# A change to a kernel

A Trainium2 kernel in Tile for eight cores. Each change is traced through the code before it is run; then its result is given, and at the end why.

## The inputs

From the reference program:

~~~python
D_MODEL = 2048
BATCH = 1
SEQ = 512
DEPTH = 1
CHUNK = 64
MIX_WIDTH = D_MODEL
POOL_WIDTH = MIX_WIDTH // 2
POOL_WINDOWS = (2, 4, 8, 16)
POOL_GROUP = POOL_WIDTH // len(POOL_WINDOWS)
HGRN_WIDTH = MIX_WIDTH - POOL_WIDTH
HGRN_HEAD_DIM = 128
HGRN_HEADS = HGRN_WIDTH // HGRN_HEAD_DIM
IN_WIDTH = POOL_WIDTH + 4 * HGRN_WIDTH
D_FF = 4 * D_MODEL
EPS = 1e-6
kernel_name = "hybrid_pool_hgrn2_sandwich_block"
_drawn_inputs = setup_float32
def setup_float32(seed: int = 0) -> dict:
    key = jax.random.key(0)
    ks = jax.random.split(key, 16)
    f32 = jnp.float32
    nrm = lambda k, s, sc: jax.random.normal(k, s, f32) * sc
    gain = lambda k, s: 1.0 + 0.05 * jax.random.normal(k, s, f32)
    return {
        "x": jax.random.normal(ks[0], (BATCH, SEQ, D_MODEL), f32),
        "w_in": nrm(ks[1], (DEPTH, D_MODEL, IN_WIDTH), D_MODEL ** -0.5),
        "pool_w": nrm(ks[2], (DEPTH, len(POOL_WINDOWS), POOL_GROUP, POOL_GROUP), POOL_GROUP ** -0.5),
        "pool_b": nrm(ks[3], (DEPTH, len(POOL_WINDOWS), POOL_GROUP), 0.02),
        "pool_scale": gain(ks[4], (DEPTH, POOL_WIDTH)),
        "lb_logits": nrm(ks[5], (DEPTH + 1, HGRN_WIDTH), 0.5),
        "hgrn_norm_w": gain(ks[6], (DEPTH, HGRN_WIDTH)),
        "w_out": nrm(ks[7], (DEPTH, MIX_WIDTH, D_MODEL), MIX_WIDTH ** -0.5),
        "norm_mix_pre": gain(ks[8], (DEPTH, D_MODEL)),
        "norm_mix_post": gain(ks[9], (DEPTH, D_MODEL)),
        "norm_mlp_pre": gain(ks[10], (DEPTH, D_MODEL)),
        "norm_mlp_post": gain(ks[11], (DEPTH, D_MODEL)),
        "w_mlp_in": nrm(ks[12], (DEPTH, D_MODEL, D_FF), D_MODEL ** -0.5),
        "w_mlp_out": nrm(ks[13], (DEPTH, D_FF, D_MODEL), D_FF ** -0.5),
    }
def setup_float32(seed=0):
    import zlib
    import numpy as np
    out = dict(_drawn_inputs(seed))
    spreads = {}
    factors = {'pool_b': 5.34}
    for name, (base, spread) in spreads.items():
        noise = np.random.default_rng([zlib.crc32(name.encode()), seed]).standard_normal(out[name].shape)
        drawn = base * np.exp(spread * noise) if base else spread * noise
        out[name] = __import__('jax').numpy.asarray(drawn.astype(out[name].dtype))
    for name, factor in factors.items():
        out[name] = (out[name] * factor).astype(out[name].dtype)
    return out
def setup_inputs():
    return {k: jnp.asarray(v).astype(jnp.bfloat16) for k, v in setup_float32(0).items()}
~~~

## The kernel

This version passes the check below. Parts that the changes do not touch are left out, as marked.

~~~python
import numpy as np
import ml_dtypes
import concourse.bass as bass
from concourse import mybir
ALL = ("core_a", "core_b", "hbm")
GROUPS = [list(range(8))]
BF = mybir.dt.bfloat16
F32 = mybir.dt.float32
ACT = mybir.ActivationFunctionType
ALU = mybir.AluOpType
EPS = 1e-6
LN_EXP_SET = 6
def input_shard_spec():
    return {
        "x": (None, ALL, None),
        "pool_w": (None, ("core_a", "core_b"), None, "hbm"),
        "pool_b": (None, ("core_a", "core_b"), "hbm"),
        "pool_scale": (None, ALL),
        "lb_logits": (None, ALL),
        "hgrn_norm_w": (None, ALL),
        "w_out": (None, None, ALL),
        "norm_mix_post": (None, ALL),
# ... lines 23 to 38 left out
        first = ((d >= 0) & (d < w)) / cnt - (d == 0)
# ... lines 40 to 42 left out
def kernel(tc, ins, outs):
# ... lines 44 to 50 left out
    ET = mybir.EngineType
# ... lines 52 to 55 left out
    ):
        xrow = keep.tile([64, 2048], BF, name="xrow", tag="xrow")
        nc.scalar.dma_start(out=xrow[:], in_=ins["x"][0])
        vt0 = keep.tile([16, 128], BF, name="vt0")
# ... lines 60 to 63 left out
        ident_t = keep.tile([128, 128], BF, name="ident")
# ... lines 65 to 69 left out
        cons = keep.tile([128, 128], BF, name="cons")
        lbv = keep.tile([128, 2], BF, name="lbv")
        scr = keep.tile([1, 64], BF, name="scr")
        gates = [0]
        def gate(ap):
            n = gates[0]
            gates[0] += 1
            nc.sync.dma_start(out=scr[0:1, 4 * n : 4 * n + 4], in_=ap)
        win = keep.tile([128, 16, 640], BF, name="win", tag="win")
        wv = ins["w_in"][0].rearrange("(k p) (s c) -> p k s c", p=128, s=5)
        my = bass.ds(pid * 128, 128)
        F_, Q_, G_, U_, I_ = 0, 128, 256, 384, 512
        SEC = {F_: 2, Q_: 1, G_: 4, U_: 0, I_: 3}
        def load_win(dst, c):
            ks = slice(4 * c, 4 * c + 4)
            nc.sync.dma_start(out=win[:, ks, dst : dst + 128], in_=wv[:, ks, SEC[dst], my])
        xw = keep.tile([128, 16, 512], BF, name="xw")
        xtr = keep.tile([128, 8, 2, 64], BF, name="xtr")
        rrow = keep.tile([1, 2, 8, 64], BF, name="rrow")
        ra = [keep.tile([128, 2, 8, 256], BF, name=f"ra{h}") for h in range(2)]
        zr = [keep.tile([128, 2, 8, 256], BF, name=f"zr{h}") for h in range(2)]
        st = [keep.tile([8, 256], F32, name="st0"), keep.tile([8, 2, 256], BF, name="st1")]
        xst = [keep.tile([128, 8, 2], F32, name=f"xst{h}") for h in range(2)]
        fst = [keep.tile([128, 8, 1], F32, name=f"fst{i}") for i in range(4)]
        fresh = [keep.tile([128, 8, 2, 256], BF, name=f"fresh{i}") for i in range(4)]
        xwf = xw[:].rearrange("p a b -> p (a b)")
        pair = lambda ap: ap.rearrange("p (r n t) -> p r n t", r=8, n=2)
        raf = [t[:].rearrange("p a b c -> p (a b c)") for t in ra]
        ffr = [
            [pair(raf[0]), pair(xwf[:, 0:4096]), pair(xwf[:, 4096:8192]), fresh[0][:]],
# ... lines 100 to 103 left out
        ident32 = keep.tile([128, 128], F32, name="ident32")
        v.tensor_copy(out=ident32[:], in_=ident)
        one8 = keep.tile([8, 128], BF, name="one8")
        v.memset(one8[:], 1.0)
        one8f = keep.tile([8, 128], F32, name="one8f")
        v.memset(one8f[:], 1.0)
        eps_t = keep.tile([128, 1], F32, name="eps_t")
        v.memset(eps_t[:], EPS)
        def rsqrt(o, i, scale):
            s.activation(o, i, ACT.Ln, bias=eps_t[0 : i.shape[0]], scale=scale)
            s.activation(o, o, ACT.Exp, scale=-0.5)
        with tc.collective(
            replica_groups=GROUPS,
            shared_outs=[t[:] for t in (xw, xtr, rrow, *ra, *zr, *st, *xst, *fst, *fresh)],
            sems=41,
        ) as cc, tc.manual_schedule(engines={ET.PE, ET.Activation, ET.DVE, ET.Pool, ET.SP}):
            sems = list(cc.sems)
            def send(dst, src, pat, kind="repeat"):
                sem = sems.pop(0)
                inc = cc.remote_dma_broadcast_einops(dst, src, remote_sem=sem, **{kind: pat})
                cc.wait_inc(sem, inc, acquire=[dst])
            with tc.sbuf_pool(name="hg", bufs=1) as hg:
                T = lambda n, dt=F32, shape=(128, 512), **k: hg.tile(list(shape), dt, name=n, **k)
# ... lines 127 to 131 left out
                one = keep.tile([128, 1], BF, name="one")
                g.memset(one[:], 1.0)
                avg_t = keep.tile([128, 128], BF, name="avg_t")
# ... lines 135 to 142 left out
                xtl = keep.tile([128, 16, 64], BF, name="xtl", tag="xtl")
                xraw = keep.tile([128, 16, 64], BF, name="xraw", tag="xraw")
                praw = pss.tile([128, 16, 64], BF, name="praw", tag="ps")
                pv0 = pss.tile([128, 16], BF, name="pv0", tag="ps")
# ... lines 147 to 150 left out
                wpre = keep.tile([128, 16], F32, name="wpre")
                v.tensor_copy(out=wpre[:], in_=pv0[:])
                def gather_x(c):
                    send(
                        xw[:, 4 * c : 4 * c + 4, :].rearrange("p k (r t) -> p k r t", r=8),
                        xtl[:, 4 * c : 4 * c + 4, :],
                        "R p k t -> S p k R t",
                    )
# ... lines 159 to 167 left out
                warm = pacc.tile([128, 512], F32, name="warm", tag="acc")
                def warm_up(n):
                    for _ in range(n):
                        pe.matmul(warm[:], k128[:, 0, :], k128[:].rearrange("p a b -> p (a b)"), start=True, stop=True)
                warm_up(3)
                prow = pss.tile([1, 64], F32, name="prow", tag="ps")
                pe.transpose(prow[:], rr[:], ident32[0:64, 0:64])
                rhl = keep.tile([1, 2, 64], BF, name="rhl")
# ... lines 176 to 182 left out
                vt = keep.tile([7, 128], BF, name="vt")
# ... lines 184 to 195 left out
                nc.sync.dma_start(out=lbv[:], in_=ins["lb_logits"].rearrange("r p -> p r"))
                gate(rhl[0:1, 1, 0:4])
                for c in range(4):
                    load_win(Q_, c)
                for c in range(4):
                    load_win(U_, c)
                band = keep.tile([128, 384], BF, name="band")
                nc.sync.dma_start(out=band[:], in_=band_d[bass.ds(pid, 1)].rearrange("o p f -> (o p) f"))
                pw = keep.tile([128, 2, 128], BF, name="pw")
                nc.sync.dma_start(out=pw[:], in_=ins["pool_w"][0, 0].rearrange("(a p) c -> p a c", p=128))
                nc.sync.dma_start(out=cons[:], in_=cons_d[:, :])
                mask = cons[:]
                for c in range(4):
                    load_win(G_, c)
                for c in range(2):
                    load_win(I_, c)
                wo = keep.tile([128, 16, 256], BF, name="wo")
                wov = ins["w_out"][0].rearrange("(k p) c -> p k c", p=128)
                def load_wo(c):
                    nc.sync.dma_start(out=wo[:, 8 * c : 8 * c + 8], in_=wov[:, 8 * c : 8 * c + 8])
                k32 = T("k32", BF, (128, 4, 512), tag="k32")
                v.memset(k32[:], 0.0)
                lbl = T("lbl", F32, (128, 8))
                v.tensor_tensor(out=lbl[:, 2:3], in0=lbv[:, 0:1], in1=lbv[:, 1:2], op=ALU.max)
                v.tensor_scalar(out=lbl[:, 0:2], in0=lbv[:], scalar1=lbl[:, 2:3], scalar2=None, op0=ALU.subtract)
                s.activation(lbl[:, 3:5], lbl[:, 0:2], ACT.Exp)
                v.tensor_tensor(out=lbl[:, 5:6], in0=lbl[:, 3:4], in1=lbl[:, 4:5], op=ALU.add)
                s.activation(lbl[:, 6:7], lbl[:, 5:6], ACT.Ln)
                lb = T("lb_", F32, (128, 1))
                v.reciprocal(out=lb[:], in_=lbl[:, 5:6])
# ... lines 226 to 228 left out
                def project(dst, hooks={}):
                    p = pacc.tile([128, 512], F32, name=f"p{dst}", tag="acc")
                    for k in range(16):
                        pe.matmul(p[:], win[:, k, dst : dst + 128], xw[:, k, :], start=k == 0, stop=k == 15)
                        if k in hooks:
                            hooks[k]()
                    return p
                R = T("R")
                rc = keep.tile([128, 4], F32, name="rc")
                def row_factors():
                    rps = pacc.tile([128, 512], F32, name="rps", tag="acc")
                    flat = rrow[:].rearrange("p n r t -> p n (r t)")
                    for n in range(2):
                        pe.matmul(rps[:], one8[0:1, :], flat[:, n, :], start=n == 0, stop=n == 1)
                    s.copy(out=R[:], in_=rps[:])
                def column_factors():
                    rcp = pss.tile([128, 4], F32, name="rcp", tag="ps")
                    flat = rrow[:].rearrange("p n r t -> p n (r t)")
                    for i in range(4):
                        for n in range(2):
                            pe.matmul(rcp[:, i : i + 1], flat[:, n, 128 * i : 128 * i + 128], one8[0:1, 0:1], start=n == 0, stop=n == 1)
                    v.tensor_copy(out=rc[:], in_=rcp[:])
# ... lines 251 to 283 left out
                def gate_mm(h, ks=range(16)):
                    if 0 in ks:
                        pg[h] = pacc.tile([128, 256], F32, name="pg", tag="acc")
                    for k in ks:
                        pe.matmul(
                            pg[h][:], win[:, k, G_ : G_ + 128], xw[:, k, 256 * h : 256 * h + 256],
                            start=k == 0, stop=k == 15,
                        )
                def gate_in(h):
                    hs = slice(256 * h, 256 * h + 256)
                    v.tensor_tensor(out=zg[:, hs], in0=pg[h][:], in1=R[:, hs], op=ALU.mult)
                    v.tensor_scalar(out=zg[:, hs], in0=zg[:, hs], scalar1=-80.0, scalar2=None, op0=ALU.max)
                def sigmoid(h):
                    hs = slice(256 * h, 256 * h + 256)
                    s.activation(sg[:, hs], zg[:, hs], ACT.Exp, scale=-1.0)
                    s.activation(sg[:, hs], sg[:, hs], ACT.Ln, bias=1.0)
                    s.activation(sg[:, hs], sg[:, hs], ACT.Exp, scale=-1.0)
# ... lines 301 to 303 left out
                def project_nat(h, sec, cs_=range(4)):
                    if 0 in cs_:
                        ui[h, sec] = pacc.tile([128, 2, 128], F32, name="ui", tag="acc")
                    for c in cs_:
                        for k in range(4 * c, 4 * c + 4):
                            for j in range(2):
                                t0 = 256 * h + 128 * j
                                pe.matmul(
                                    ui[h, sec][:, j, :], xw[:, k, t0 : t0 + 128], win[:, k, sec : sec + 128],
                                    start=k == 0 and j == 0, stop=k == 15, skip_group_check=True,
                                )
                def scale_nat(h, sec, eng):
                    dst = uv[:, int(sec == I_), 2 * h : 2 * h + 2, :]
                    if eng is v:
                        v.tensor_tensor(
                            out=dst, in0=ui[h, sec][:],
                            in1=rc[:, 2 * h : 2 * h + 2].unsqueeze(2).to_broadcast([128, 2, 128]), op=ALU.mult,
                        )
                    else:
                        for j in range(2):
                            s.mul(out=dst[:, j, :], in_=ui[h, sec][:, j, :], mul=rc[:, 2 * h + j : 2 * h + j + 1])
                project_nat(0, U_)
                gate_mm(0, range(0, 7))
                og, sq, ds_, rn, ys, pn, po, pd, pps = ([None, None] for _ in range(9))
                def pool(h):
                    pd[h] = pss.tile([128, 256], F32, name="pd", tag="ps")
                    for j in range(2):
                        t = 2 * h + j
                        o = pd[h][:, 128 * j : 128 * j + 128]
                        pe.matmul(o, un[:, t, :], band[:, 0:128] if t else band[:, 256:384], start=True, stop=t == 0)
                        if t:
                            pe.matmul(o, un[:, t - 1, :], band[:, 128:256], start=False, stop=True)
                    ds_[h] = T("ds_", BF, (128, 256), bufs=2)
                    if h:
                        v.tensor_copy(out=ds_[h][:], in_=pd[h][:])
                    else:
                        s.copy(out=ds_[h][:], in_=pd[h][:])
                    send(rd[h], ds_[h][:], "R p t -> S p R t")
                def pool_mix(h):
                    pp = pss.tile([128, 256], F32, name="pp", tag="ps")
                    for a in range(2):
                        pe.matmul(pp[:], pw[:, a, :], rd[h][:, bass.ds(pid // 2 * 2 + a, 1), :], start=a == 0, stop=a == 1)
                    pps[h] = T("pps", BF, (128, 256), bufs=2)
                    v.tensor_scalar(out=pps[h][:], in0=pp[:], scalar1=pbias, scalar2=pscale, op0=ALU.add, op1=ALU.mult)
                    send(ra[h][:, 0], pps[h][:], "R p t -> S p R t")
                dd, ex, ql = {}, {}, {}
                def diff(L):
                    n, c = 512 // L, (7 if L == 16 else L // 2 - 1)
                    bv = b[:].rearrange("p (n l) -> p n l", l=L)
                    dd[L] = T(f"d{L}", F32, (128, n, L), tag="d16" if L == 16 else "dl", bufs=1 if L == 16 else 2)
                    (g if L == 16 else v).tensor_tensor(out=dd[L][:], in0=bv, in1=bv[:, :, c : c + 1].to_broadcast([128, n, L]), op=ALU.subtract)
                def exps(L):
                    n, hl, d = 512 // L, L // 2, dd[L]
                    ex[L] = T(f"ex{L}", BF, (128, n, L), tag="ex", bufs=3)
                    s.activation(ex[L][:, :, 0:hl], d[:, :, 0:hl], ACT.Exp, scale=-1.0)
                    s.activation(ex[L][:, :, hl:L], d[:, :, hl:L], ACT.Exp)
                def keys(L):
                    n, hl = 512 // L, L // 2
                    kv = kk[:].rearrange("p (n l) -> p n l", l=L)[:, :, 0:hl]
                    if L == 128:
                        g.tensor_tensor(out=k128[:, :, 0:64], in0=kv, in1=ex[L][:, :, 0:hl], op=ALU.mult)
                        return
                    per = 128 // L
                    kz = (k64 if L == 64 else k32)[:].rearrange("p t (a b) -> p t a b", b=L)
                    kz = kz[:, :, 0 : per * per : per + 1, 0:hl]
                    g.tensor_tensor(
                        out=kz,
                        in0=kv.rearrange("p (t a) l -> p t a l", t=4),
                        in1=ex[L][:, :, 0:hl].rearrange("p (t a) l -> p t a l", t=4),
                        op=ALU.mult,
                    )
                def queries(L):
                    n, hl = 512 // L, L // 2
                    qv = q[:].rearrange("p (n l) -> p n l", l=L)[:, :, hl:L]
                    if L == 128:
                        v.tensor_tensor(out=q128[:, :, 64:128], in0=qv, in1=ex[L][:, :, hl:L], op=ALU.mult)
                        return
                    ql[L] = T(f"ql{L}", BF, (128, n, hl))
                    v.tensor_tensor(out=ql[L][:], in0=qv, in1=ex[L][:, :, hl:L], op=ALU.mult)
# ... lines 383 to 397 left out
                exps(32)
                scale_nat(0, U_, v)
                v.tensor_tensor(out=q[:], in0=pq[:], in1=R[:], op=ALU.mult)
                pool(0)
                gate(ds_[0][0:1, 0:4])
                for c in range(2, 4):
                    load_win(I_, c)
                load_wo(0)
                gate_mm(0, range(7, 16))
                queries(128)
                queries(64)
                queries(32)
                gate_in(0)
                keys(128)
                keys(64)
                keys(32)
                df = dd[16][:].rearrange("p n l -> p (n l)")
                ekb = T("ekb", BF, tag="ex", bufs=3)
                eqb = T("eqb", BF)
                s.activation(ekb[:], df, ACT.Exp, scale=-1.0)
                s.activation(eqb[:], df, ACT.Exp)
                v.tensor_tensor(out=kb[:], in0=kk[:], in1=ekb[:], op=ALU.mult)
                v.tensor_tensor(out=qb[:], in0=q[:], in1=eqb[:], op=ALU.mult)
                def far_exps(h):
                    o, c_ = 256 * h, slice(256 + 128 * h, 384 + 128 * h)
                    s.activation(ek[:, c_], b[:, o : o + 128], ACT.Exp, bias=b[:, o + 127 : o + 128], scale=-1.0)
                    s.activation(eq[:, c_], b[:, o + 128 : o + 256], ACT.Exp, bias=nm[:, 2 * h : 2 * h + 1])
                def far(h):
                    o, c_ = 256 * h, slice(256 + 128 * h, 384 + 128 * h)
                    g.tensor_tensor(out=k256[:, h, :], in0=kk[:, o : o + 128], in1=ek[:, c_], op=ALU.mult)
                    v.tensor_tensor(out=q256[:, h, :], in0=q[:, o + 128 : o + 256], in1=eq[:, c_], op=ALU.mult)
                def far_half():
                    s.activation(ek[:, 0:256], b[:, 0:256], ACT.Exp, bias=b[:, 255:256], scale=-1.0)
                    s.activation(eq[:, 0:256], b[:, 256:512], ACT.Exp, bias=nm[:, 1:2])
                    g.tensor_tensor(out=k512[:], in0=kk[:, 0:256], in1=ek[:, 0:256], op=ALU.mult)
                    v.tensor_tensor(out=q512[:], in0=q[:, 256:512], in1=eq[:, 0:256], op=ALU.mult)
                far_exps(0)
                far(0)
                pv = pss.tile([128, 32], BF, name="pv", tag="ps")
                pe.transpose(pv[:, 0:7], vt[:], ident[0:7, 0:7])
                vc = keep.tile([128, 7], F32, name="vc")
                v.tensor_copy(out=vc[:], in_=pv[:, 0:7])
                hnw, pbias, pscale, wpost, wmpre = (
                    vc[:, voff[n]] for n in ("hnw", "pb", "ps", "wpost", "wmpre")
                )
                project_nat(0, I_, (0, 1))
                sc = pacc.tile([128, 4, 128], F32, name="sc", tag="acc")
                sb = pacc.tile([128, 4, 128], F32, name="sb", tag="acc")
                for t in range(4):
                    pe.matmul(sc[:, t, :], k128[:, t, :], q128[:, t, :], start=True, stop=False)
                    for a in range(2):
                        pe.matmul(
                            sc[:, t, 64 * a + 32 : 64 * a + 64], k64[:, t, 128 * a : 128 * a + 128],
                            ql[64][:, 2 * t + a, :], start=False, stop=False,
                        )
                    for a in range(4):
                        pe.matmul(
                            sc[:, t, 32 * a + 16 : 32 * a + 32], k32[:, t, 128 * a : 128 * a + 128],
                            ql[32][:, 4 * t + a, :], start=False, stop=a == 3,
                        )
                scs = T("scs", BF, (128, 4, 128))
                v.tensor_copy(out=scs[:], in_=sc[:])
                sigmoid(0)
                for t in range(4):
                    pe.matmul(sb[:, t, :], kb[:, 128 * t : 128 * t + 128], qb[:, 128 * t : 128 * t + 128], start=True, stop=True)
                sbs = T("sbs", BF, (128, 4, 128))
                v.tensor_tensor(out=sbs[:], in0=sb[:], in1=mask.unsqueeze(1).to_broadcast([128, 4, 128]), op=ALU.mult)
                s2s = T("s2s", BF, (128, 2, 128))
                def far_scores(h):
                    s2 = pss.tile([128, 128], F32, name="s2", tag="ps")
                    pe.matmul(s2[:], k256[:, h, :], q256[:, h, :], start=True, stop=True)
                    if h:
                        v.tensor_copy(out=s2s[:, h, :], in_=s2[:])
                    else:
                        s.copy(out=s2s[:, h, :], in_=s2[:])
                far_scores(0)
                gate_mm(1, range(0, 4))
                pool_mix(0)
                gate(pps[0][0:1, 0:4])
                load_wo(1)
                project_nat(0, I_, (2, 3))
                scale_nat(0, I_, v)
                gate_mm(1, range(4, 8))
                w12 = keep.tile([128, 2], F32, name="w12")
                g.tensor_tensor(out=w12[:], in0=wpost, in1=wmpre, op=ALU.mult)
                far_exps(1)
                PIECES = [(slice(0, 128), slice(128, 256)), (slice(0, 256),)]
                def attend(h):
                    po[h] = pss.tile([128, 256], F32, name="po", tag="ps")
                    for j in range(2):
                        t = 2 * h + j
                        o = po[h][:, 128 * j : 128 * j + 128]
                        terms = [(vv[:, t, :], scs[:, t, :]), (vv[:, t, :], sbs[:, t, :])]
                        if j:
                            terms.append((vv[:, t - 1, :], s2s[:, h, :]))
                        if h:
                            terms += [(vv[:, i, :], cs[:, i, 128 * j : 128 * j + 128]) for i in range(2)]
                        for n, (l, r) in enumerate(terms):
                            pe.matmul(o, l, r, start=n == 0, stop=n == len(terms) - 1)
                    og[h] = T("og", F32, (128, 256), bufs=2)
                    v.tensor_tensor(out=og[h][:], in0=po[h][:], in1=sg[:, 256 * h : 256 * h + 256], op=ALU.mult)
                    sq[h] = T("sq", BF, (128, 256), bufs=2)
                    s.activation(sq[h][:], og[h][:], ACT.Square)
                def norm(h):
                    pn[h] = pss.tile([128, 256], F32, name="pn", tag="ps")
                    pe.matmul(pn[h][:], avg, sq[h][:], start=True, stop=True)
                    rn[h] = T("rn", F32, (128, 256), bufs=2)
                    rsqrt(rn[h][:], pn[h][:], 1.0)
                    ys[h] = T("ys", BF, (128, 256), bufs=2)
                    for t_ in PIECES[h]:
                        v.scalar_tensor_tensor(out=ys[h][:, t_], in0=og[h][:, t_], scalar=hnw, in1=rn[h][:, t_], op0=ALU.mult, op1=ALU.mult)
                        send(ra[h][:, 1, :, t_], ys[h][:, t_], "R p t -> S p R t")
                w1v = ins["w_mlp_in"][0].rearrange("(r m p) c -> p m r c", p=128, m=2)
                w1a = keep.tile([128, 2, 8, 512], BF, name="w1a", tag="w1a")
                w1b = keep.tile([128, 2, 8, 512], BF, name="w1b", tag="win")
                def load_w1(gr, pieces):
                    for i in pieces:
                        m, r = i // 4, i % 4
                        nc.sync.dma_start(
                            out=(w1a, w1b)[gr][:, m, 2 * r : 2 * r + 2],
                            in_=w1v[:, m, 2 * r : 2 * r + 2, 512 * gr : 512 * gr + 512],
                        )
                attend(0)
                gate_mm(1, range(8, 14))
                norm(0)
                gate_mm(1, range(14, 16))
                project_nat(1, I_, (0, 1))
                send(
                    xtr[:], xraw[:].rearrange("p (s m) t -> p s m t", s=8),
                    "R p (S o) m t -> S p (R o) m t", kind="rearrange",
                )
                gate(ys[0][0:1, 128:132])
                load_w1(0, range(3))
                far(1)
# ... lines 532 to 534 left out
                def far_half_scores():
                    cp = pacc.tile([128, 2, 256], F32, name="cp", tag="acc")
                    for t in range(2):
                        pe.matmul(cp[:, t, :], k512[:, 128 * t : 128 * t + 128], q512[:], start=True, stop=True)
                    v.tensor_copy(out=cs[:], in_=cp[:])
                cs = T("cs", BF, (128, 2, 256))
                xw2 = {}
                xw2_t = keep.tile([128, 2, 2, 256], F32, name="xw2_t", tag="xrow")
                def scaled_x(h):
                    xw2[h] = xw2_t[:, h]
                    for m in range(2):
                        g.tensor_scalar(
                            out=xw2[h][:, m, :].rearrange("p (r t) -> p r t", r=4), in0=xtr[:, 4 * h : 4 * h + 4, m, :],
                            scalar1=wmpre[:, m : m + 1], scalar2=None, op0=ALU.mult,
                        )
                scaled_x(0)
                pm, sqm, sts = {}, {}, {}
                def outproj(h, m):
                    if m is None:
                        pm[h] = [pacc.tile([128, 256], F32, name=f"pm{i}", tag="acc") for i in range(2)]
                        sqm[h] = keep.tile([128, 2, 256], BF, name="sqm")
                        for i in range(2):
                            for k in range(8):
                                pe.matmul(
                                    pm[h][i][:], wo[:, k, 128 * i : 128 * i + 128], ra[h][:, 0, k, :],
                                    start=k == 0, stop=False, skip_group_check=True,
                                )
                        return
                    first = PIECES[h][0]
                    todo = [(m, t_) for t_ in PIECES[h] if h or t_.start]
                    if h == 0 and m == 0:
                        todo = [(0, first), (1, first)] + todo
                    for i, t_ in todo:
                        for k in range(8):
                            pe.matmul(
                                pm[h][i][:, t_], wo[:, 8 + k, 128 * i : 128 * i + 128], ra[h][:, 1, k, t_],
                                start=False, stop=k == 7, skip_group_check=True,
                            )
                    s.activation(sqm[h][:, m, :], pm[h][m][:], ACT.Square)
                def stat(h):
                    pst = pss.tile([1, 256], F32, name="pst", tag="ps")
                    for m in range(2):
                        pe.matmul(pst[:], one[:, 0:1], sqm[h][:, m, :], start=m == 0, stop=m == 1)
                    if h == 0:
                        sts[h] = keep.tile([1, 256], F32, name="sts0")
                        v.tensor_copy(out=sts[h][:], in_=pst[:])
                        send(st[h][:], sts[h][:], "R p t -> S (R p) t")
                        return
                    sts[h] = keep.tile([1, 2, 256], BF, name="sts")
                    s.copy(out=sts[h][:, 0, :], in_=pst[:])
                    v.tensor_tensor(out=sts[h][:, 1, :], in0=pst[:], in1=sts[h][:, 0, :], op=ALU.subtract)
                    send(st[h][:], sts[h][:], "R p n t -> S (R p) n t")
                outproj(0, None)
                project_nat(1, I_, (2,))
                outproj(0, 0)
                outproj(0, 1)
                project_nat(1, I_, (3,))
                stat(0)
                scale_nat(1, I_, v)
                gate(sts[0][0:1, 0:2].bitcast(BF))
                load_w1(0, range(3, 5))
                x2t, zs, tt = {}, {}, {}
                tt_t = keep.tile([128, 2, 2, 256], F32, name="tt_t", tag="tt")
                def residual(h):
                    pr = pss.tile([128, 256], F32, name="pr", tag="ps")
                    if h == 0:
                        pe.matmul(pr[:], one8f[:], st[h][:], start=True, stop=True)
                    else:
                        for n in range(2):
                            pe.matmul(pr[:], one8[:], st[h][:, n, :], start=n == 0, stop=n == 1)
                    r1 = keep.tile([128, 256], F32, name="r1")
                    rsqrt(r1[:], pr[:], 1.0 / 2048)
                    x2t[h] = keep.tile([128, 2, 256], F32, name=f"x2t{h}", tag="xraw" if h else "xtl")
                    zs[h] = keep.tile([128, 2, 256], BF, name="zs", tag="zs")
                    tt[h] = tt_t[:, h]
                    for m in range(2):
                        ts_ = PIECES[h] if m == 0 else PIECES[1]
                        for t_ in ts_:
                            v.tensor_tensor(out=tt[h][:, m, t_], in0=pm[h][m][:, t_], in1=r1[:, t_], op=ALU.mult)
                        for t_ in ts_:
                            v.scalar_tensor_tensor(
                                out=zs[h][:, m, t_], in0=tt[h][:, m, t_], scalar=w12[:, m : m + 1], in1=xw2[h][:, m, t_],
                                op0=ALU.mult, op1=ALU.add,
                            )
                            send(zr[h][:, m, :, t_], zs[h][:, m, t_], "R p t -> S p R t")
                def skip(h):
                    for m in range(2):
                        v.scalar_tensor_tensor(
                            out=x2t[h][:, m, :].rearrange("p (r t) -> p r t", r=4),
                            in0=tt[h][:, m, :].rearrange("p (r t) -> p r t", r=4), scalar=wpost[:, m : m + 1],
                            in1=xtr[:, 4 * h : 4 * h + 4, m, :], op0=ALU.mult, op1=ALU.add,
                        )
                far_scores(1)
                far_half_scores()
                project_nat(1, U_, (0, 1))
                residual(0)
                gate(zs[0][0:1, 1, 0:4])
                load_w1(0, range(5, 8))
                project_nat(1, U_, (2, 3))
                scale_nat(1, U_, s)
                scaled_x(1)
                pool(1)
                attend(1)
                def mlp1_mm(h, gr, hooks={}):
                    ps = [(pss if (h, gr, i) == (0, 1, 1) else pacc).tile([128, 2, 256], F32, name=f"m1_{i}", tag="ps" if (h, gr, i) == (0, 1, 1) else "acc") for i in range(2)]
                    w = (w1a, w1b)[gr]
                    for m in range(2):
                        for t_ in PIECES[1 if gr or m else h]:
                            for r in range(8):
                                for n in range(4):
                                    pe.matmul(
                                        ps[n // 2][:, n % 2, t_], w[:, m, r, 128 * n : 128 * n + 128], zr[h][:, m, r, t_],
                                        start=m == 0 and r == 0 and n % 2 == 0 and t_.start == 0, stop=m == 1 and r == 7,
                                        skip_group_check=True,
                                    )
                                kx = 8 * m + r
                                if kx in hooks and t_.stop == 256:
                                    hooks[kx]()
                    return ps
                def norm1():
                    norm(1)
                    skip(0)
                def pool1():
                    pool_mix(1)
                    gate(ys[1][0:1, 0:4])
                    load_w1(1, range(8))
                m1_00 = mlp1_mm(0, 0, {
                    1: norm1, 6: pool1, 12: lambda: outproj(1, None),
                    13: lambda: outproj(1, 0), 14: lambda: outproj(1, 1), 15: lambda: stat(1),
                })
            with tc.sbuf_pool(name="late", bufs=1) as late:
                L_ = lambda n, dt=F32, shape=(128, 256), **k: late.tile(list(shape), dt, name=n, **k)
                w2v = ins["w_mlp_out"][0].rearrange("(r n p) c -> p r n c", p=128, r=8)
                w2a = L_("w2a", BF, (128, 4, 8, 256))
                w2b = keep.tile([128, 4, 8, 256], BF, name="w2b", tag="w1a")
                rw_mlp = L_("rw_mlp", BF)
                x2 = L_("x2", F32, (128, 4, 256))
                a2 = L_("a2", F32, (128, 4))
                a4 = L_("a4", F32, (128, 4))
                lna2 = L_("lna2", F32, (128, 4))
                ss = {}
                def rows_a(h):
                    ss[h] = L_("ss", F32, (128, 2), bufs=2)
                    for j in range(2):
                        px = pss.tile([128, 256], F32, name="px", tag="ps")
                        for m in range(2):
                            pe.transpose(px[:, 128 * m : 128 * m + 128], x2t[h][:, m, 128 * j : 128 * j + 128], ident32[:])
                        v.tensor_copy(out=x2[:, 2 * h + j, :], in_=px[:])
                        jk = L_("jk", BF, (128, 256), bufs=2)
                        s.activation(jk[:], px[:], ACT.Square, accum_out=ss[h][:, j : j + 1])
                    send(xst[h][:], ss[h][:], "R p f -> S p R f")
                def rows_b(h):
                    sl = slice(2 * h, 2 * h + 2)
                    sm = L_("sm", F32, (128, 2), bufs=2)
                    v.tensor_reduce(out=sm[:], in_=xst[h][:].rearrange("p r f -> p f r"), axis=mybir.AxisListType.X, op=ALU.add)
                    v.tensor_scalar(out=sm[:], in0=sm[:], scalar1=1.0 / 2048, scalar2=EPS, op0=ALU.mult, op1=ALU.add)
                    v.reciprocal(out=a2[:, sl], in_=sm[:])
                    s.activation(lna2[:, sl], a2[:, sl], ACT.Ln)
                    v.tensor_tensor(out=a4[:, sl], in0=a2[:, sl], in1=a2[:, sl], op=ALU.mult)
                    v.tensor_scalar(out=a4[:, sl], in0=a4[:, sl], scalar1=1.0 / 2048, scalar2=None, op0=ALU.mult)
                fs = {}
                def mlp1_out(h, gr, ps):
                    for i in range(2):
                        rl_ = L_("relu", BF, (128, 2, 256), bufs=2)
                        s.activation(rl_[:], ps[i][:], ACT.Relu)
                        fs[h, gr, i] = L_("fs", BF, (128, 2, 256), bufs=2)
                        v.tensor_tensor(out=fs[h, gr, i][:], in0=rl_[:], in1=rl_[:], op=ALU.mult)
                        send(ffr[h][2 * gr + i], fs[h, gr, i][:], "R p n t -> S p R n t")
                def mlp1(h, gr, hooks={}):
                    mlp1_out(h, gr, mlp1_mm(h, gr, hooks))
                mlp1_out(0, 0, m1_00)
                def res1():
                    residual(1)
                    skip(1)
                    gate(zs[1][0:1, 1, 0:4])
# ... lines 710 to 720 left out
                for i in range(4):
                    h, j = i // 2, i % 2
                    p2 = pacc.tile([128, 256], F32, name="p2", tag="acc")
                    for n in range(8):
                        for r in range(8):
                            pe.matmul(
                                p2[:], ffr[h][n // 2][:, r, n % 2, 128 * j : 128 * j + 128],
                                (w2a if n < 4 else w2b)[:, n % 4, r, :],
                                start=n == 0 and r == 0, stop=n == 7 and r == 7,
                            )
                    ssf = L_("ssf", F32, (128, 1), bufs=2)
                    jk = L_("jk", BF, (128, 256), bufs=2)
                    s.activation(jk[:], p2[:], ACT.Square, accum_out=ssf[:])
                    send(fst[i][:], ssf[:], "R p f -> S p R f")
                    fw = L_("fw", F32, (128, 256), bufs=2)
                    v.tensor_tensor(out=fw[:], in0=p2[:], in1=rw_mlp[:], op=ALU.mult)
                    co = L_("co", F32, (128, 1), bufs=2)
                    v.tensor_reduce(out=co[:], in_=fst[i][:].rearrange("p r f -> p (r f)"), axis=mybir.AxisListType.X, op=ALU.add)
                    s.activation(co[:], co[:], ACT.Ln, bias=eps_t[:], scale=a4[:, i : i + 1])
                    s.activation(co[:], co[:], ACT.Exp, scale=-0.5, bias=lna2[:, i : i + 1])
                    fo = L_("fo", BF, (128, 256), bufs=2)
                    v.scalar_tensor_tensor(out=fo[:], in0=fw[:], scalar=co[:], in1=x2[:, i, :], op0=ALU.mult, op1=ALU.add)
                    n = 1 if i < 3 else 4
                    for c in range(n):
                        lo, hi = 128 // n * c, 128 // n * (c + 1)
                        send(fin[i][lo:hi], fo[lo:hi, :], "R p f -> S p R f")
                        (nc.scalar if c % 2 else nc.sync).dma_start(
                            out=out[0, 128 * i + lo : 128 * i + hi, :].rearrange("p (r c) -> p r c", r=8),
                            in_=fin[i][lo:hi],
                        )
~~~

## The check

Each version is built for the chip and then run in the instruction-level simulator with its race detector on. The run must end, and the outputs must be finite and agree with the reference within bounds. A version can fail by a data race, a semaphore race, a deadlock, NaN or inf, wrong values, a read of memory that it has not written, or a refusal by the build. The simulator fills memory that was never written with NaN and refuses most reads of bytes that still belong to an earlier tile. Tile gives a tile its slot at its first write; tiles of one tag take their slots in the order in which the code first writes them, while other ready work may be reordered; a deadlock over slots is found when the kernel is built. The race detector takes semaphore waits and drains, with what follows from them, as order. Queue order serves between TensorE's matmuls and transposes, except in the row-tile case below; on another engine it does not order a compute instruction's write after an earlier compute instruction's read, whatever the distance. It also counts as data races, when nothing orders them, two engines on one PSUM bank and 32-partition quadrant, reads included; two matmuls from different row tiles of one tiling mode into one bank and quadrant; and two Pool instructions in which different Q7 cores both read or both write the same 16 partitions, the cores being counted from each operand's start partition. A wait on an engine's compute instruction covers its earlier compute instructions. Most reads of SBUF or PSUM bytes last written under another tensor's name are refused, padding included.

## Change 1, to the kernel above

~~~diff
--- before.py
+++ after.py
@@ -88,7 +88,7 @@
         rrow = keep.tile([1, 2, 8, 64], BF, name="rrow")
         ra = [keep.tile([128, 2, 8, 256], BF, name=f"ra{h}") for h in range(2)]
         zr = [keep.tile([128, 2, 8, 256], BF, name=f"zr{h}") for h in range(2)]
-        st = [keep.tile([8, 256], F32, name="st0"), keep.tile([8, 2, 256], BF, name="st1")]
+        st = [keep.tile([8, 256], BF, name=f"st{h}") for h in range(2)]
         xst = [keep.tile([128, 8, 2], F32, name=f"xst{h}") for h in range(2)]
         fst = [keep.tile([128, 8, 1], F32, name=f"fst{i}") for i in range(4)]
         fresh = [keep.tile([128, 8, 2, 256], BF, name=f"fresh{i}") for i in range(4)]
@@ -105,8 +105,8 @@
         v.tensor_copy(out=ident32[:], in_=ident)
         one8 = keep.tile([8, 128], BF, name="one8")
         v.memset(one8[:], 1.0)
-        one8f = keep.tile([8, 128], F32, name="one8f")
-        v.memset(one8f[:], 1.0)
+        mean8 = keep.tile([8, 128], BF, name="mean8")
+        v.memset(mean8[:], 1.0 / 2048)
         eps_t = keep.tile([128, 1], F32, name="eps_t")
         v.memset(eps_t[:], EPS)
         def rsqrt(o, i, scale):
@@ -207,7 +207,7 @@
                 mask = cons[:]
                 for c in range(4):
                     load_win(G_, c)
-                for c in range(2):
+                for c in range(4):
                     load_win(I_, c)
                 wo = keep.tile([128, 16, 256], BF, name="wo")
                 wov = ins["w_out"][0].rearrange("(k p) c -> p k c", p=128)
@@ -338,6 +338,9 @@
                         v.tensor_copy(out=ds_[h][:], in_=pd[h][:])
                     else:
                         s.copy(out=ds_[h][:], in_=pd[h][:])
+                    if h:
+                        send_pool(h)
+                def send_pool(h):
                     send(rd[h], ds_[h][:], "R p t -> S p R t")
                 def pool_mix(h):
                     pp = pss.tile([128, 256], F32, name="pp", tag="ps")
@@ -400,8 +403,6 @@
                 v.tensor_tensor(out=q[:], in0=pq[:], in1=R[:], op=ALU.mult)
                 pool(0)
                 gate(ds_[0][0:1, 0:4])
-                for c in range(2, 4):
-                    load_win(I_, c)
                 load_wo(0)
                 gate_mm(0, range(7, 16))
                 queries(128)
@@ -411,6 +412,7 @@
                 keys(128)
                 keys(64)
                 keys(32)
+                send_pool(0)
                 df = dd[16][:].rearrange("p n l -> p (n l)")
                 ekb = T("ekb", BF, tag="ex", bufs=3)
                 eqb = T("eqb", BF)
@@ -440,7 +442,6 @@
                 hnw, pbias, pscale, wpost, wmpre = (
                     vc[:, voff[n]] for n in ("hnw", "pb", "ps", "wpost", "wmpre")
                 )
-                project_nat(0, I_, (0, 1))
                 sc = pacc.tile([128, 4, 128], F32, name="sc", tag="acc")
                 sb = pacc.tile([128, 4, 128], F32, name="sb", tag="acc")
                 for t in range(4):
@@ -471,13 +472,12 @@
                     else:
                         s.copy(out=s2s[:, h, :], in_=s2[:])
                 far_scores(0)
-                gate_mm(1, range(0, 4))
+                project_nat(0, I_)
+                scale_nat(0, I_, v)
+                gate_mm(1, range(0, 2))
                 pool_mix(0)
                 gate(pps[0][0:1, 0:4])
                 load_wo(1)
-                project_nat(0, I_, (2, 3))
-                scale_nat(0, I_, v)
-                gate_mm(1, range(4, 8))
                 w12 = keep.tile([128, 2], F32, name="w12")
                 g.tensor_tensor(out=w12[:], in0=wpost, in1=wmpre, op=ALU.mult)
                 far_exps(1)
@@ -518,10 +518,10 @@
                             in_=w1v[:, m, 2 * r : 2 * r + 2, 512 * gr : 512 * gr + 512],
                         )
                 attend(0)
-                gate_mm(1, range(8, 14))
+                gate_mm(1, range(2, 11))
                 norm(0)
-                gate_mm(1, range(14, 16))
-                project_nat(1, I_, (0, 1))
+                gate_mm(1, range(11, 16))
+                project_nat(1, I_, (0,))
                 send(
                     xtr[:], xraw[:].rearrange("p (s m) t -> p s m t", s=8),
                     "R p (S o) m t -> S p (R o) m t", kind="rearrange",
@@ -549,61 +549,42 @@
                         )
                 scaled_x(0)
                 pm, sqm, sts = {}, {}, {}
-                def outproj(h, m):
-                    if m is None:
+                def outproj(h, src, parts, first=False, last=False):
+                    if first:
                         pm[h] = [pacc.tile([128, 256], F32, name=f"pm{i}", tag="acc") for i in range(2)]
                         sqm[h] = keep.tile([128, 2, 256], BF, name="sqm")
-                        for i in range(2):
-                            for k in range(8):
-                                pe.matmul(
-                                    pm[h][i][:], wo[:, k, 128 * i : 128 * i + 128], ra[h][:, 0, k, :],
-                                    start=k == 0, stop=False, skip_group_check=True,
-                                )
-                        return
-                    first = PIECES[h][0]
-                    todo = [(m, t_) for t_ in PIECES[h] if h or t_.start]
-                    if h == 0 and m == 0:
-                        todo = [(0, first), (1, first)] + todo
-                    for i, t_ in todo:
+                    for i, t_ in parts:
                         for k in range(8):
                             pe.matmul(
-                                pm[h][i][:, t_], wo[:, 8 + k, 128 * i : 128 * i + 128], ra[h][:, 1, k, t_],
-                                start=False, stop=k == 7, skip_group_check=True,
+                                pm[h][i][:, t_], wo[:, 8 * src + k, 128 * i : 128 * i + 128], ra[h][:, src, k, t_],
+                                start=first and k == 0, stop=last and k == 7, skip_group_check=True,
                             )
-                    s.activation(sqm[h][:, m, :], pm[h][m][:], ACT.Square)
+                    if last:
+                        s.activation(sqm[h][:, i, :], pm[h][i][:], ACT.Square)
+                full = slice(0, 256)
                 def stat(h):
                     pst = pss.tile([1, 256], F32, name="pst", tag="ps")
                     for m in range(2):
                         pe.matmul(pst[:], one[:, 0:1], sqm[h][:, m, :], start=m == 0, stop=m == 1)
-                    if h == 0:
-                        sts[h] = keep.tile([1, 256], F32, name="sts0")
-                        v.tensor_copy(out=sts[h][:], in_=pst[:])
-                        send(st[h][:], sts[h][:], "R p t -> S (R p) t")
-                        return
-                    sts[h] = keep.tile([1, 2, 256], BF, name="sts")
-                    s.copy(out=sts[h][:, 0, :], in_=pst[:])
-                    v.tensor_tensor(out=sts[h][:, 1, :], in0=pst[:], in1=sts[h][:, 0, :], op=ALU.subtract)
-                    send(st[h][:], sts[h][:], "R p n t -> S (R p) n t")
-                outproj(0, None)
-                project_nat(1, I_, (2,))
-                outproj(0, 0)
-                outproj(0, 1)
-                project_nat(1, I_, (3,))
+                    sts[h] = keep.tile([1, 256], BF, name="sts")
+                    v.tensor_copy(out=sts[h][:], in_=pst[:])
+                    send(st[h][:], sts[h][:], "R p t -> S (R p) t")
+                outproj(0, 0, [(0, full), (1, full)], first=True)
+                pa, pb = PIECES[0]
+                outproj(0, 1, [(0, pa), (1, pa)])
+                outproj(0, 1, [(0, pb)], last=True)
+                outproj(0, 1, [(1, pb)], last=True)
+                project_nat(1, I_, (1,))
                 stat(0)
-                scale_nat(1, I_, v)
-                gate(sts[0][0:1, 0:2].bitcast(BF))
+                gate(sts[0][0:1, 0:4])
                 load_w1(0, range(3, 5))
                 x2t, zs, tt = {}, {}, {}
                 tt_t = keep.tile([128, 2, 2, 256], F32, name="tt_t", tag="tt")
                 def residual(h):
                     pr = pss.tile([128, 256], F32, name="pr", tag="ps")
-                    if h == 0:
-                        pe.matmul(pr[:], one8f[:], st[h][:], start=True, stop=True)
-                    else:
-                        for n in range(2):
-                            pe.matmul(pr[:], one8[:], st[h][:, n, :], start=n == 0, stop=n == 1)
+                    pe.matmul(pr[:], mean8[:], st[h][:], start=True, stop=True)
                     r1 = keep.tile([128, 256], F32, name="r1")
-                    rsqrt(r1[:], pr[:], 1.0 / 2048)
+                    rsqrt(r1[:], pr[:], 1.0)
                     x2t[h] = keep.tile([128, 2, 256], F32, name=f"x2t{h}", tag="xraw" if h else "xtl")
                     zs[h] = keep.tile([128, 2, 256], BF, name="zs", tag="zs")
                     tt[h] = tt_t[:, h]
@@ -626,11 +607,12 @@
                         )
                 far_scores(1)
                 far_half_scores()
-                project_nat(1, U_, (0, 1))
+                project_nat(1, I_, (2, 3))
+                scale_nat(1, I_, v)
                 residual(0)
                 gate(zs[0][0:1, 1, 0:4])
                 load_w1(0, range(5, 8))
-                project_nat(1, U_, (2, 3))
+                project_nat(1, U_)
                 scale_nat(1, U_, s)
                 scaled_x(1)
                 pool(1)
@@ -659,8 +641,8 @@
                     gate(ys[1][0:1, 0:4])
                     load_w1(1, range(8))
                 m1_00 = mlp1_mm(0, 0, {
-                    1: norm1, 6: pool1, 12: lambda: outproj(1, None),
-                    13: lambda: outproj(1, 0), 14: lambda: outproj(1, 1), 15: lambda: stat(1),
+                    1: norm1, 6: pool1, 11: lambda: outproj(1, 1, [(0, full), (1, full)], first=True),
+                    13: lambda: outproj(1, 0, [(0, full)], last=True), 14: lambda: outproj(1, 0, [(1, full)], last=True), 15: lambda: stat(1),
                 })
             with tc.sbuf_pool(name="late", bufs=1) as late:
                 L_ = lambda n, dt=F32, shape=(128, 256), **k: late.tile(list(shape), dt, name=n, **k)
@@ -670,8 +652,7 @@
                 rw_mlp = L_("rw_mlp", BF)
                 x2 = L_("x2", F32, (128, 4, 256))
                 a2 = L_("a2", F32, (128, 4))
-                a4 = L_("a4", F32, (128, 4))
-                lna2 = L_("lna2", F32, (128, 4))
+                a2s = L_("a2s", F32, (128, 4))
                 ss = {}
                 def rows_a(h):
                     ss[h] = L_("ss", F32, (128, 2), bufs=2)
@@ -689,9 +670,7 @@
                     v.tensor_reduce(out=sm[:], in_=xst[h][:].rearrange("p r f -> p f r"), axis=mybir.AxisListType.X, op=ALU.add)
                     v.tensor_scalar(out=sm[:], in0=sm[:], scalar1=1.0 / 2048, scalar2=EPS, op0=ALU.mult, op1=ALU.add)
                     v.reciprocal(out=a2[:, sl], in_=sm[:])
-                    s.activation(lna2[:, sl], a2[:, sl], ACT.Ln)
-                    v.tensor_tensor(out=a4[:, sl], in0=a2[:, sl], in1=a2[:, sl], op=ALU.mult)
-                    v.tensor_scalar(out=a4[:, sl], in0=a4[:, sl], scalar1=1.0 / 2048, scalar2=None, op0=ALU.mult)
+                    v.tensor_scalar(out=a2s[:, sl], in0=a2[:, sl], scalar1=2048.0**-0.5, scalar2=None, op0=ALU.mult)
                 fs = {}
                 def mlp1_out(h, gr, ps):
                     for i in range(2):
@@ -730,14 +709,13 @@
                             )
                     ssf = L_("ssf", F32, (128, 1), bufs=2)
                     jk = L_("jk", BF, (128, 256), bufs=2)
-                    s.activation(jk[:], p2[:], ACT.Square, accum_out=ssf[:])
+                    s.activation(jk[:], p2[:], ACT.Square, scale=a2s[:, i : i + 1], accum_out=ssf[:])
                     send(fst[i][:], ssf[:], "R p f -> S p R f")
                     fw = L_("fw", F32, (128, 256), bufs=2)
-                    v.tensor_tensor(out=fw[:], in0=p2[:], in1=rw_mlp[:], op=ALU.mult)
+                    v.scalar_tensor_tensor(out=fw[:], in0=p2[:], scalar=a2[:, i : i + 1], in1=rw_mlp[:], op0=ALU.mult, op1=ALU.mult)
                     co = L_("co", F32, (128, 1), bufs=2)
                     v.tensor_reduce(out=co[:], in_=fst[i][:].rearrange("p r f -> p (r f)"), axis=mybir.AxisListType.X, op=ALU.add)
-                    s.activation(co[:], co[:], ACT.Ln, bias=eps_t[:], scale=a4[:, i : i + 1])
-                    s.activation(co[:], co[:], ACT.Exp, scale=-0.5, bias=lna2[:, i : i + 1])
+                    g.tensor_scalar(out=co[:], in0=co[:], scalar1=EPS, scalar2=-0.5, op0=ALU.add, op1=ALU.pow)
                     fo = L_("fo", BF, (128, 256), bufs=2)
                     v.scalar_tensor_tensor(out=fo[:], in0=fw[:], scalar=co[:], in1=x2[:, i, :], op0=ALU.mult, op1=ALU.add)
                     n = 1 if i < 3 else 4
~~~

### Trace

1. Hunks in order.
 - `st`: two [8,256] BF tiles replace one F32 tile and one hi/lo pair.
 - `one8f` goes, and `mean8` (BF, 1/2048) comes.
 - All four `load_win(I_, c)` run early.
 - The pool send is split into `send_pool`; `send_pool(0)` moves behind `keys(32)`.
 - `project_nat(0, I_)` moves behind `sc`/`sb` (tag "acc").
 - `gate_mm(1)` and `project_nat(1, I_)` are cut at other points.
 - `outproj` and `stat` are rewritten; `residual` uses `mean8` and scale 1.0.
 - `project_nat(1, I_, (2, 3))` moves in front of `residual(0)`, and all of section U goes behind it.
 - The mlp hooks become 11, 13, 14, 15, with the two sources swapped.
 - `a4`/`lna2` become `a2s`, and the tail uses a Pool `pow`.

2. Statistics path. `stat` writes `sts[h]` [1,256] BF by `v.tensor_copy` from `pst`, then sends with "R p t -> S (R p) t" into `st[h]` [8,256] BF. With p=1 and R=8 this gives 8 rows of 512 bytes on both sides. `st` remains in `shared_outs` through `*st`. `sts` has one name for both halves: `sts[1]` reuses the slot after the copy, send and gate of `sts[0]`, all earlier in the code. The gate copies four BF elements into `scr`, also BF. Rows are written by all eight cores before the read, through `acquire=[dst]`.

3. Value: `pe.matmul(pr[:], mean8[:], st[h][:], start=True, stop=True)` contracts 8 partitions and gives sum/2048. 1/2048 is a power of two, hence exact in bf16. `rsqrt(..., 1.0)` adds EPS after the mean, as `scale=1.0/2048` did. Is one bf16 rounding too coarse? The relative error is at most about 2^-9 per row of the sum, halved by the root. That is the size of one bf16 rounding of an output. It does not threaten the values.

4. `load_win(I_, c)` for c=2,3 writes `win[:, 8:16, 512:640]`. Nothing reads that section before `project_nat(0, I_)`, and the loads come earlier in the code. `w1b` takes the slot of `win` only in `load_w1(1, ...)` inside `pool1`, after `project_nat(1, U_)`. This closes.

5. `pool(0)` now only fills `ds_[0]` by `s.copy`; the gate reads it, and `send_pool(0)` follows `keys(32)`. `send_pool` is bound before `pool(0)` is called. Can `pool_mix(0)` read `rd[0]` before any send exists? `pool_mix(0)` is several blocks later, after `far_scores(0)`. For h=1, `if h: send_pool(h)` sends in place. The number of sends is unchanged: pool two, stat two, the rest untouched. So `sems=41` still serves, and each send pops its own semaphore. If the send sits on the Pool queue, the instructions ahead of it are `keys`, which wait only for local exponentials, so no core waits on another here. The place where `rd` is defined is left out.

6. Tag "acc", in order of first write: `ui[0,U]`, `pg[0]`, `sc`, `sb`, `ui[0,I]`, `pg[1]`, `ui[1,I]`, `pm0`, `pm1`, `cp`, `ui[1,U]`, then two m1 tiles and two `pm`. The number of buffers is left out. What is alive at each point?
 - At `ui[0,I]`: `ui[0,U]` has been read by `scale_nat(0, U_, v)` and `pg[0]` by `gate_in(0)`; `sc` and `sb` were copied earlier.
 - At `cp`: `ui[1,I]`, `pm0`, `pm1` and `cp` are alive, four in all.
 - At `ui[1,U]`: `ui[1,I]` has been read and `residual(0)` has read both `pm`.
 The old code held `pm0`, `pm1` and `cp`, then `pm0`, `pm1` and `ui[1,U]` there, three by the same count. In the mlp phase, two m1 and two `pm` again make four. With a four-deep ring every displaced tile has its readers earlier in the code, except that `cp` displaces `pg[1]`, whose reader `gate_in(1)` is in left-out lines (532 to 534 stand in the place for it). No slot cycle appears.

7. Split chains. `gate_mm(1)` runs over 0-1, 2-10 and 11-15: sixteen k, start at 0, stop at 15. `project_nat(1, I_)` runs over c = 0, 1, 2-3: k 0-3, 4-7, 8-15, start once at k=0, j=0. The j=1 columns rely on cleared bits, which the Trainium skill's PSUM page gives for one `first_mm` over the whole bank. No other tile shares the bank, so interleaving is harmless.

8. Consumers of V and U. `attend(0)` needs `vv` tiles 0 and 1: `scale_nat(0, I_, v)` is before it. `attend(1)` needs tiles 2 and 3, and also 0 and 1 with `cs`: `scale_nat(1, I_, v)` is before `residual(0)`. `pool(1)` needs `un[:, 1..3]`: `scale_nat(1, U_, s)` is before it.

9. `outproj` for h=0: src 0, both full tiles, start at k=0 in each tile's own bank. Then src 1 with pa=0:128 on both, pb=128:256 on tile 0 with `last`, and pb on tile 1 with `last`. Each tile gets 8 + 8 terms per column. The pa matmuls now have `stop=False`; is that a fault? The PSUM page says `last_mm` behaves as 0x0, and `skip_group_check=True` is set. After the loop, `i` in `sqm[h][:, i, :]` is that of the single part, 0 then 1. The Square of `pm[0][0]` runs beside matmuls into `pm[0][1]`, another bank.

10. For h=1: hook 11 does src 1 with `first=True` on both; 13 and 14 add src 0 with `last`; 15 runs `stat(1)`. `norm1` at 1 and `pool1` at 6 supply `ra[1][:,1]` and `ra[1][:,0]`. `full` is bound before use. wo chunks: src 1 reads `wo[:, 8:16]`, loaded by `load_wo(1)`.

11. Remote overwrite of `xw` and `ra[0]`: `ffr[0]` puts mlp results there. Can another core write `xw` while this core still runs `project_nat(1, U_)`, now wholly after the `zr[0]` send? The other core's `mlp1_out(0, 0)` needs its kx=15 matmuls, queued behind hook 11. Hook 11 waits for `ra[1][:,1]` from this core, hence for `ys[1]`, hence for this core's `norm(1)` matmul, which comes after all its `xw` reads. The TensorE page states that matmuls complete in program order. The `ra[0]` reads are earlier still. This closes by that chain, and the swapped order makes the wait come earlier.

12. Last phase. `a2s` = a2/sqrt(2048), so `Square(scale*p2)` sums to a2²·p2²/2048, which is the old `a4*sum`. `co` = (sum+EPS)^-0.5, and `fw` carries the factor a2 formerly in `lna2`. The product is the same. `scale=a2s[:, i:i+1]` is a [128,1] F32 SBUF pointer, legal for ACTIVATE. `scalar_tensor_tensor` has one PSUM tensor input, `p2`, and a pointer scalar in SBUF.

13. `g.tensor_scalar(out=co, in0=co, ..., op1=ALU.pow)`: the operand is SBUF only, so the PSUM ban is not touched. DVE writes, Pool rewrites, DVE reads; Tile tracks these three accesses of `co`. The base is positive (a sum of squares plus EPS), so no NaN. Whether the Pool ALU accepts `pow` the Trainium skill does not say; no printed line forbids it. If sends share the Pool queue, pow(i) waits on `fst[i]`, which every core sends before its own pow(i): no cycle.

14. Removed names `one8f`, `a4`, `lna2`: every printed use is rewritten. Lines 710 to 720 hold the calls of `rows_b`, left out; the displayed loop does not contain it, so `a2s` is written before the loop. Space shrinks in every altered tile.

15. Weighing: no fault follows from the printed lines. The riskiest new access is the later `xw` read in `project_nat(1, U_)` against remote `ffr[0]` writes, closed by hook 11's wait on `ra[1][:,1]`. The remaining doubts are `pow` on Pool and the left-out buffer counts. The forecast is a pass.

Verdict before the run: it passes the check (chance of passing: 80 in 100).

### Result

The version was refused by the build.

~~~text
AssertionError: tensor_scalar on nc.gpsimd: op0=add and op1=pow must each be one of bypass, add, subtract, mult, max, min, is_equal, is_gt, is_ge, is_le, is_lt, the Pool engine's TENSOR_SCALAR op set (neuron-cc: NCC_IXCG966 "Instruction engine check failed (Pool)"; a bit-vector op pair is a Vector-engine-only form there, NCC_IBIR766). not_equal and the bit-vector ops run on nc.vector.tensor_scalar; divide, pow, mod and abs_max on neither engine's tensor_scalar
~~~

## Trying a fix

The message refuses a `tensor_scalar` on `nc.gpsimd` whose `op0` is add and `op1` is pow: add is in the Pool engine's set and pow is not. The only such call is the line that change 1 puts behind the `tensor_reduce` of `fst[i]`, `g.tensor_scalar(out=co[:], ..., scalar2=-0.5, op0=ALU.add, op1=ALU.pow)`. Step 13 of the trace left the operation open and did not find the fault. The other printed Pool `tensor_scalar`, in `scaled_x`, uses mult alone. A repair has to supply (sum + EPS)^-0.5 in `co`. Moving the call to `v` would not do, since the message bars pow from both engines' `tensor_scalar`. `rsqrt(co[:], co[:], 1.0)` does: Ln with bias `eps_t` (EPS), then Exp with scale -0.5. The factor `a2` stays in `fw`, and `a2s` in the Square.

~~~diff
--- before.py
+++ after.py
@@ -716,5 +716,5 @@
                     co = L_("co", F32, (128, 1), bufs=2)
                     v.tensor_reduce(out=co[:], in_=fst[i][:].rearrange("p r f -> p (r f)"), axis=mybir.AxisListType.X, op=ALU.add)
-                    g.tensor_scalar(out=co[:], in0=co[:], scalar1=EPS, scalar2=-0.5, op0=ALU.add, op1=ALU.pow)
+                    rsqrt(co[:], co[:], 1.0)
                     fo = L_("fo", BF, (128, 256), bufs=2)
                     v.scalar_tensor_tensor(out=fo[:], in0=fw[:], scalar=co[:], in1=x2[:, i, :], op0=ALU.mult, op1=ALU.add)
~~~

Both activations have the forms that the passing kernel already used on `co`, with `eps_t` covering all 128 partitions, so the refusal goes. The argument of Ln is a sum of squares plus EPS, hence positive. No tile, semaphore or space is added. The Activation queue waits for `fst[i]` as before the change. The refusal may have hidden a slot deadlock over "acc" or a race from the moved matmuls and sends; the recount shows none, so a pass is likely. Chance of passing: 82 in 100.

The patched version passed the check.

The pass confirms that the refused call was the only thing stopping this version and that the moved matmuls, sends and loads hold in the check; the version was not run on a chip. The patch cures the fault. It adds no order beyond the two in-place writes of `co`, and gives up only the part of the change that moved this inverse square root from the Scalar engine to Pool. One sentence before the run was inexact: the old activations on `co` took `a4` as scale and `lna2` as bias, while the patched ones have the form that `rsqrt` already has in `norm`.

## Why change 1 failed

The rule is the build's own, carried by its message: each op of a Pool `tensor_scalar` is tested against a fixed set while the kernel is built, before data, semaphores or slots count. Before the change, the final loop formed `co` by an Ln and an Exp on the Scalar engine, and every printed Pool instruction with arithmetic used `mult` or `subtract`.

On a chip. The build refuses this version, so no program exists and nothing reaches a chip.

The trace in hindsight. Step 13 stood on the faulty line. It tested the memory, the dependencies on `co`, the sign of the base and a possible cycle. On the operation itself it wrote "no printed line forbids it" and moved on. That treated the absence of a prohibition as permission; step 15 kept it only as a remaining doubt.

The printed code gave a warning, not proof: in the printed parts of the kernel before the change no `ALU.pow` appears, and each inverse square root goes through `rsqrt` or a Ln and Exp pair. The op was new there and should have lowered the odds further.

Step 6 leaned on an assumed four-deep ring whose count is not printed; the patched version keeps that tile order and passed, so the build's slot check is met. Step 3 understated the rounding: with eight significant bits, one bf16 rounding errs by up to about 2^-8 relative, not 2^-9, and the root halves that to about 2^-9; its conclusion holds, since the patched version keeps the bf16 sums.

To carry over. When a change moves arithmetic to `nc.gpsimd.tensor_scalar`, check `op0` and `op1` each against the Pool op set the message lists; `pow` is on neither the Pool nor the Vector engine's `tensor_scalar`, so (x + EPS)^-0.5 needs another form, such as the kernel's `rsqrt`.
